# Residual stream moved from feature-major to token-major layout, with gate, output, mix and FFN projections as row-type products and deferred transposes back into the split operand tables

A Trainium2 kernel in Tile, reviewed for correctness before it was run.

## The reference

~~~python
import jax, jax.numpy as jnp
from jax import lax
import numpy as np
D_MODEL = 2048
BATCH = 1
SEQ = 256
DEPTH = 1
CHUNK = 64
HEAD_DIM = 128
N_HEADS_SB = 8
N_HEADS_CA = 8
W_SB = N_HEADS_SB * HEAD_DIM
W_CA = N_HEADS_CA * HEAD_DIM
LEFT_CHUNKS = 8
BAND = (LEFT_CHUNKS + 1) * CHUNK
REL_CLIP = 128
N_REL = REL_CLIP + CHUNK
Q_BLOCK = 128
D_FF = -(-8 * D_MODEL // (3 * 256)) * 256
D_PLE = 256
EPS = 1e-6
NEG = -1e30
IN_COLS = 3 * W_SB + 3 * W_CA + 2 * D_MODEL
kernel_name = "hybrid_stickbreak_chunkrel_block"
def rmsnorm(x, g):
    xf = x.astype(jnp.float32)
    y = xf * lax.rsqrt(jnp.mean(xf * xf, axis=-1, keepdims=True) + EPS)
    return (y * g.astype(jnp.float32)).astype(x.dtype)
def stick_breaking_attention(q, k, v):
    B, S, H, Dh = q.shape
    scale = Dh ** -0.5
    outs = []
    for qb in range(S // Q_BLOCK):
        t0 = qb * Q_BLOCK
        t1 = t0 + Q_BLOCK
        kb = k[:, :t1]
        vb = v[:, :t1]
        z = jnp.einsum('bqhd,bkhd->bhqk', q[:, t0:t1], kb).astype(jnp.float32) * scale
        past = jnp.arange(t1)[None, :] < jnp.arange(t0, t1)[:, None]
        log_keep = jnp.where(past, jax.nn.log_sigmoid(-z), 0.0)
        between = lax.cumsum(log_keep, axis=3, reverse=True) - log_keep
        a = jnp.where(past, jnp.exp(jax.nn.log_sigmoid(z) + between), 0.0)
        outs.append(jnp.einsum('bhqk,bkhd->bqhd', a.astype(v.dtype), vb))
    return jnp.concatenate(outs, axis=1)
def chunked_relpos_attention(q, k, v, rel_bias):
    B, S, H, Dh = q.shape
    nc = S // CHUNK
    pad = LEFT_CHUNKS * CHUNK
    scale = Dh ** -0.5
    kp = jnp.pad(k, ((0, 0), (pad, 0), (0, 0), (0, 0)))
    vp = jnp.pad(v, ((0, 0), (pad, 0), (0, 0), (0, 0)))
    qc = jnp.moveaxis(q.reshape(B, nc, CHUNK, H, Dh), 1, 0)
    s_loc = jnp.arange(BAND)[None, :]
    rel = s_loc - (jnp.arange(CHUNK)[:, None] + pad)
    rel_idx = jnp.clip(rel, -REL_CLIP, CHUNK - 1) + REL_CLIP
    bias = rel_bias.astype(jnp.float32)[:, rel_idx]
    def one_chunk(args):
        c, qblk = args
        start = c * CHUNK
        kb = lax.dynamic_slice_in_dim(kp, start, BAND, axis=1)
        vb = lax.dynamic_slice_in_dim(vp, start, BAND, axis=1)
        valid = (start + s_loc) >= pad
        z = jnp.einsum('bqhd,bkhd->bhqk', qblk, kb).astype(jnp.float32) * scale + bias
        w = jax.nn.softmax(jnp.where(valid, z, NEG), axis=-1)
        return jnp.einsum('bhqk,bkhd->bqhd', w.astype(v.dtype), vb)
    out = lax.map(one_chunk, (jnp.arange(nc), qc))
    return jnp.moveaxis(out, 0, 1).reshape(B, S, H, Dh)
def setup_inputs(seed: int = 0) -> dict:
    key = jax.random.key(seed)
    ks = jax.random.split(key, 16)
    f32 = jnp.float32
    def w(k, shape, fan_in):
        return jax.random.normal(k, shape, f32) * fan_in ** -0.5
    def gain(k, shape):
        return 1.0 + 0.05 * jax.random.normal(k, shape, f32)
    return {
        "x": jax.random.normal(ks[0], (BATCH, SEQ, D_MODEL), f32),
        "p": jax.random.normal(ks[1], (DEPTH, BATCH, SEQ, D_PLE), f32),
        "w_in": w(ks[2], (DEPTH, D_MODEL, IN_COLS), D_MODEL),
        "w_sb_out": w(ks[3], (DEPTH, W_SB, D_MODEL), W_SB),
        "w_ca_out": w(ks[4], (DEPTH, W_CA, D_MODEL), W_CA),
        "w_mix_out": w(ks[5], (DEPTH, D_MODEL, D_MODEL), D_MODEL),
        "rel_bias": 0.3 * jax.random.normal(ks[6], (DEPTH, N_HEADS_CA, N_REL), f32),
        "g_mix": gain(ks[7], (DEPTH, D_MODEL)),
        "g_ffn": gain(ks[8], (DEPTH, D_MODEL)),
        "g_ple": gain(ks[9], (DEPTH, D_MODEL)),
        "g_final": gain(ks[10], (D_MODEL,)),
        "w_ffn_in": w(ks[11], (DEPTH, D_MODEL, 2 * D_FF), D_MODEL),
        "w_ffn_out": w(ks[12], (DEPTH, D_FF, D_MODEL), D_FF),
        "w_ple_in": w(ks[13], (DEPTH, D_PLE, D_MODEL), D_PLE),
        "w_ple_gate": w(ks[14], (DEPTH, D_MODEL, D_MODEL), D_MODEL),
    }
def reference(x, p, w_in, w_sb_out, w_ca_out, w_mix_out, rel_bias, g_mix, g_ffn, g_ple, g_final,
              w_ffn_in, w_ffn_out, w_ple_in, w_ple_gate):
    B, S, _ = x.shape
    splits = [W_SB, 2 * W_SB, 3 * W_SB, 3 * W_SB + W_CA, 3 * W_SB + 2 * W_CA, 3 * W_SB + 3 * W_CA,
              3 * W_SB + 3 * W_CA + D_MODEL]
    for i in range(DEPTH):
        h = rmsnorm(x, g_mix[i])
        proj = h @ w_in[i]
        q_sb, k_sb, v_sb, q_ca, k_ca, v_ca, gate_sb, gate_ca = jnp.split(proj, splits, axis=-1)
        y_sb = stick_breaking_attention(q_sb.reshape(B, S, N_HEADS_SB, HEAD_DIM),
                                        k_sb.reshape(B, S, N_HEADS_SB, HEAD_DIM),
                                        v_sb.reshape(B, S, N_HEADS_SB, HEAD_DIM)).reshape(B, S, W_SB)
        y_ca = chunked_relpos_attention(q_ca.reshape(B, S, N_HEADS_CA, HEAD_DIM),
                                        k_ca.reshape(B, S, N_HEADS_CA, HEAD_DIM),
                                        v_ca.reshape(B, S, N_HEADS_CA, HEAD_DIM),
                                        rel_bias[i]).reshape(B, S, W_CA)
        merged = (jax.nn.sigmoid(gate_sb) * (y_sb @ w_sb_out[i])
                  + jax.nn.sigmoid(gate_ca) * (y_ca @ w_ca_out[i]))
        x = x + merged @ w_mix_out[i]
        h = rmsnorm(x, g_ffn[i])
        g_ff, u_ff = jnp.split(h @ w_ffn_in[i], 2, axis=-1)
        x = x + (jax.nn.silu(g_ff) * u_ff) @ w_ffn_out[i]
        h = rmsnorm(x, g_ple[i])
        x = x + jax.nn.sigmoid(h @ w_ple_gate[i]) * (p[i] @ w_ple_in[i])
    return rmsnorm(x, g_final)
_drawn_inputs = setup_inputs
def setup_inputs(seed=0):
    import zlib
    import numpy as np
    out = dict(_drawn_inputs(seed))
    spreads = {}
    factors = {'g_ple': 7.021}
    for name, (base, spread) in spreads.items():
        noise = np.random.default_rng([zlib.crc32(name.encode()), seed]).standard_normal(out[name].shape)
        drawn = base * np.exp(spread * noise) if base else spread * noise
        out[name] = __import__('jax').numpy.asarray(drawn.astype(out[name].dtype))
    for name, factor in factors.items():
        out[name] = (out[name] * factor).astype(out[name].dtype)
    return out
~~~

## The kernel before

This version passed the check below.

~~~python
from collections import deque
from contextlib import ExitStack
import concourse.bass as bass
import concourse.tile as tile
from concourse import mybir
from concourse.masks import make_identity
from concourse._compat import with_exitstack
F32 = mybir.dt.float32
F32R = mybir.dt.float32r
AF = mybir.ActivationFunctionType
ALU = mybir.AluOpType
AX = mybir.AxisListType
PSUM = bass.MemoryType.PSUM
P = 128
S = 256
NT = 2
D = 2048
KD = D // P
HEADS = 8
W = HEADS * P
D_FF = 5632
D_PLE = 256
CHUNK = 64
REL_CLIP = 128
N_REL = REL_CLIP + CHUNK
EPS = 1e-6
NEG = -1e30
SCALE = P**-0.5
NB = 512
FB = 256
FF_BLOCKS = [16, 16, 12]
LOAD_AHEAD = 5
SPLIT_AHEAD = 2
@with_exitstack
def block_kernel(ctx: ExitStack, tc: tile.TileContext, x, p, w_in, w_sb_out, w_ca_out, w_mix_out,
                 rel_bias, g_mix, g_ffn, g_ple, g_final, w_ffn_in, w_ffn_out, w_ple_in, w_ple_gate,
                 out):
    nc = tc.nc
    dma_w = nc.sync
    dma_x = nc.gpsimd
    xr = x[0].rearrange("(t p) d -> p t d", p=P)
    outr = out[0].rearrange("(t p) d -> p t d", p=P)
    cp = ctx.enter_context(tc.tile_pool(name="const", bufs=1))
    bp = ctx.enter_context(tc.tile_pool(name="big", bufs=1))
    wp = ctx.enter_context(tc.tile_pool(name="wts", bufs=1))
    dp = ctx.enter_context(tc.tile_pool(name="dram", bufs=1, space=bass.MemoryType.DRAM))
    ps_mm = ctx.enter_context(tc.tile_pool(name="ps_mm", bufs=4, space=PSUM))
    ps_ax = []
    def aux(name):
        return ps_ax[-1][0].tile([P, ps_ax[-1][1]], F32, tag="ax", name=name)
    nc.scalar.preload_act_table_set("natural_log_exp_and_others")
    def const(name, shape, dt=F32):
        return cp.tile(shape, dt, tag=name, name=name)
    const("fill", [P, 344])
    T1 = bp.tile([P, KD, 2, S], F32R, tag="T1", name="T1")
    T2 = bp.tile([P, KD, 2, S], F32R, tag="T2", name="T2")
    xT = bp.tile([P, KD, S], F32, tag="xT", name="xT")
    ident = const("ident", [P, P])
    make_identity(nc, ident)
    ones = const("ones", [P, P])
    nc.gpsimd.memset(ones, 1.0)
    mhalf = const("mhalf", [P, NT])
    nc.gpsimd.memset(mhalf, -0.5)
    pin_d = dp.tile([P, NT, D], F32, tag="pin_d", name="pin_d")
    ext_d = dp.tile([P, HEADS, 384], F32, tag="ext_d", name="ext_d")
    gT = const("gT", [P, 48])
    rbc = const("rbc", [P, S])
    rstd = {n: const(f"rstd_{n}", [P, NT]) for n in ("mix", "ffn", "ple")}
    sqs = const("sqs", [P, 2, S])
    def square_sum(kt, sq):
        if kt == 0:
            nc.gpsimd.tensor_copy(sqs, sq)
        else:
            nc.gpsimd.tensor_tensor(sqs, sqs, sq, ALU.add)
    def norm(n):
        both = sqs[:, 0, :]
        nc.gpsimd.tensor_tensor(both, both, sqs[:, 1, :], ALU.add)
        ps = aux("nps")
        for t in range(NT):
            nc.tensor.matmul(ps[:, t : t + 1], both[:, t * P : (t + 1) * P], ones[:, 0:1], start=True, stop=True)
        ms = const(f"ms_{n}", [P, NT])
        nc.vector.tensor_scalar(ms, ps[:, :NT], 1.0 / D, EPS, ALU.mult, ALU.add)
        return nc.gpsimd.tensor_tensor(rstd[n], ms, mhalf, ALU.pow)
    def broadcast_rstd(n, pool):
        dg = pool.tile([P, S], F32, tag="dg", name="dg")
        for t in range(NT):
            nc.vector.tensor_scalar(dg[:, t * P : (t + 1) * P], ident, rstd[n][:, t : t + 1], None, ALU.mult)
        ps = aux("rps")
        nc.tensor.matmul(ps[:, :S], ones, dg, start=True, stop=True)
        nc.vector.tensor_copy(rbc, ps[:, :S])
    pieces = []
    tasks = deque()
    done = set()
    def run_task():
        name, fn = tasks.popleft()
        fn()
        if name is not None:
            done.add(name)
    def group(kind, wsrc, n0, kts, lhs, post, needs=lambda kt: None, row0=0, keep=None):
        ncol, nk = (NB, 2) if kind == "row" else (FB, 4)
        g = dict(kind=kind, post=post, lhs=lhs, ps=None, keep=keep)
        kts = list(kts)
        for j in range(0, len(kts), nk):
            part = kts[j : j + nk]
            r = (row0 + j) * P
            pieces.append(dict(
                g=g, kts=part, ncol=ncol, first=j == 0, last=j + nk >= len(kts),
                src=wsrc[r : r + len(part) * P, n0 : n0 + ncol].rearrange("(k p) n -> p k n", p=P),
                needs=[k for k in (needs(kt) for kt in part) if k is not None],
            ))
    def load_x(kt, n):
        cs = slice(kt * P, (kt + n) * P)
        dma_w.dma_start(xt[:, :, cs], xr[:, :, cs])
    def load(pc):
        raw = wp.tile([P, 1024], F32, tag="raw", name="raw", bufs=5)
        pc["raw"] = raw
        n = len(pc["kts"]) * pc["ncol"]
        dst = raw[:, :n].rearrange("p (k n) -> p k n", n=pc["ncol"])
        at = state["loaded"]
        if at == 0:
            for k in range(2):
                if k:
                    load_x(k, 1)
                dma_w.dma_start(dst[:, k, :], pc["src"][:, k, :])
            return
        if at < KD // 2:
            load_x(2 * at, 2)
        dma_w.dma_start(dst, pc["src"])
    def split(pc):
        for k in pc["needs"]:
            while k not in done:
                run_task()
        n = len(pc["kts"]) * pc["ncol"]
        raw = pc.pop("raw")[:, :n]
        if pc["g"]["keep"] is None:
            hi = wp.tile([P, 1024], F32R, tag="hi", name="hi", bufs=3)[:, :n]
            lo = wp.tile([P, 1024], F32R, tag="lo", name="lo", bufs=3)[:, :n]
        else:
            hi, lo = (t[:, pc["kts"][0] * pc["ncol"] :][:, :n] for t in pc["g"]["keep"])
        m = n // 2 if pc is pieces[0] else n
        for c in range(0, n, m):
            nc.scalar.copy(hi[:, c : c + m], raw[:, c : c + m])
            nc.vector.tensor_tensor(lo[:, c : c + m], raw[:, c : c + m], hi.bitcast(F32)[:, c : c + m], ALU.subtract)
        pc["hi"] = hi.rearrange("p (k n) -> p k n", n=pc["ncol"])
        pc["lo"] = lo.rearrange("p (k n) -> p k n", n=pc["ncol"])
    def row_products(ps, lhs, kt, t, hi, lo, a, z):
        xh = lhs[:, kt, 0, t * P : (t + 1) * P]
        xl = lhs[:, kt, 1, t * P : (t + 1) * P]
        nc.tensor.matmul(ps, xh, hi, start=a, stop=False)
        nc.tensor.matmul(ps, xh, lo, start=False, stop=False)
        nc.tensor.matmul(ps, xl, hi, start=False, stop=z)
    def products(pc):
        g = pc["g"]
        if pc["first"]:
            g["ps"] = [ps_mm.tile([P, 512], F32, tag="mm", name=f"mm{t}") for t in range(2)]
        hi, lo, lhs = pc["hi"], pc["lo"], g["lhs"]
        for i, kt in enumerate(pc["kts"]):
            a, z = pc["first"] and i == 0, pc["last"] and i == len(pc["kts"]) - 1
            for t in range(1 if g["keep"] is not None else 2):
                ps = g["ps"][t]
                if g["kind"] == "row":
                    row_products(ps, lhs, kt, t, hi[:, i, :], lo[:, i, :], a, z)
                else:
                    f = slice(t * P, (t + 1) * P)
                    nc.tensor.matmul(ps, hi[:, i, f], lhs[:, kt, :, :].rearrange("p c s -> p (c s)"),
                                     start=a, stop=False)
                    nc.tensor.matmul(ps[:, :S], lo[:, i, f], lhs[:, kt, 0, :], start=False, stop=z)
        del pc["hi"], pc["lo"]
        if pc["last"]:
            g["post"](g["ps"])
            g["ps"] = None
    state = dict(loaded=0, split=0, at=0)
    def prefetch():
        while state["loaded"] < min(len(pieces), state["at"] + LOAD_AHEAD + 1):
            load(pieces[state["loaded"]])
            state["loaded"] += 1
        ahead = 1 if state["at"] < KD // 2 else SPLIT_AHEAD
        while state["split"] < min(len(pieces), state["at"] + ahead + 1):
            split(pieces[state["split"]])
            state["split"] += 1
    def flush(every=1):
        while state["at"] < len(pieces):
            pc = pieces[state["at"]]
            prefetch()
            products(pc)
            state["at"] += 1
            if tasks and state["at"] % every == 0:
                run_task()
    def halves(ps, pool):
        tm = pool.tile([P, S], F32, tag="tm", name="tm", bufs=2)
        nc.scalar.copy(tm, ps[:, S:])
        sm = pool.tile([P, S], F32, tag="sm", name="sm", bufs=2)
        nc.vector.tensor_tensor(sm, ps[:, :S], tm, ALU.add)
        return sm
    def put_split(dst, kt, src):
        nc.scalar.copy(dst[:, kt, 0, :], src)
        nc.vector.tensor_tensor(dst[:, kt, 1, :], src, dst.bitcast(F32)[:, kt, 0, :], ALU.subtract)
    def put_split_gain(dst, kt, src, gain):
        g = gT[:, gain + kt : gain + kt + 1]
        nc.scalar.activation(dst[:, kt, 0, :], src, AF.Identity, scale=g)
        nc.vector.scalar_tensor_tensor(dst[:, kt, 1, :], src, g, dst.bitcast(F32)[:, kt, 0, :],
                                       ALU.mult, ALU.subtract)
    mid_stack = ExitStack()
    mp = mid_stack.enter_context(tc.tile_pool(name="mid", bufs=2))
    start = ExitStack()
    ps_ax.append((start.enter_context(tc.tile_pool(name="ps_st", bufs=4, space=PSUM)), 512))
    sp = start.enter_context(tc.tile_pool(name="start", bufs=1))
    gm = sp.tile([KD, P], F32, tag="gm", name="gm")
    xt = sp.tile([P, NT, D], F32, tag="xt", name="xt")
    pt = sp.tile([P, NT, D_PLE], F32, tag="pt", name="pt")
    dma_x.dma_start(pt, p[0, 0].rearrange("(t p) d -> p t d", p=P))
    gr = sp.tile([2 * KD, P], F32, tag="gr", name="gr")
    for j, gv in enumerate((g_ffn, g_ple)):
        dma_x.dma_start(gr[KD * j : KD * j + KD, :], gv[0].rearrange("(k p) -> k p", p=P))
    pT = sp.tile([P, 2, 2, S], F32R, tag="pT", name="pT")
    def gains(src, c0, n):
        ps = aux("gps")
        nc.tensor.transpose(ps[:, :n], src, ident[:n, :n])
        nc.vector.tensor_copy(gT[:, c0 : c0 + n], ps[:, :n])
    def x_tiles(kt, ps):
        n = ps.shape[1]
        for k in range(n):
            for t in range(NT):
                nc.tensor.transpose(ps[:, k, t * P : (t + 1) * P], xt[:, t, (kt + k) * P : (kt + k + 1) * P], ident)
        for k in range(n):
            g = gT[:, kt + k : kt + k + 1]
            hi = T1[:, kt + k, 0, :]
            if k == 0:
                nc.scalar.activation(hi, ps[:, k, :], AF.Identity, scale=g)
            else:
                nc.vector.tensor_scalar(hi, ps[:, k, :], g, None, ALU.mult)
            nc.vector.scalar_tensor_tensor(T1[:, kt + k, 1, :], ps[:, k, :], g, hi.bitcast(F32),
                                           ALU.mult, ALU.subtract)
            done.add(("hmix", kt + k))
        nc.scalar.copy(xT[:, kt : kt + n, :], ps)
    def x_pair(kt):
        if kt == 0:
            for k in range(2):
                x_tiles(k, ps_mm.tile([P, 512], F32, tag="mm", name="xps")[:, :S].unsqueeze(1))
        else:
            x_tiles(kt, aux("xps").rearrange("p (k n) -> p k n", k=2))
        xk = xT[:, kt : kt + 2, :]
        sq = sp.tile([P, 2, S], F32, tag="sq", name="sq", bufs=2)
        nc.gpsimd.tensor_tensor(sq, xk, xk, ALU.mult)
        square_sum(kt, sq)
    def p_transposes():
        ps = aux("pps")[:, :512].rearrange("p (k s) -> p k s", k=2)
        for k in range(2):
            for t in range(NT):
                nc.tensor.transpose(ps[:, k, t * P : (t + 1) * P], pt[:, t, k * P : (k + 1) * P], ident)
        nc.scalar.copy(pT[:, :, 0, :], ps)
        nc.vector.tensor_tensor(pT[:, :, 1, :], ps, pT.bitcast(F32)[:, :, 0, :], ALU.subtract)
    started = {}
    def mix_norm():
        started["norm"] = norm("mix")
        broadcast_rstd("mix", sp)
    load_x(0, 1)
    dma_w.dma_start(gm, g_mix[0].rearrange("(k p) -> k p", p=P))
    gains(gm, 0, KD)
    for kt in range(0, KD, 2):
        tasks.append((None, lambda kt=kt: x_pair(kt)))
    tasks.append(("p", p_transposes))
    tasks.append((None, lambda: None))
    tasks.append((None, mix_norm))
    w2 = w_in[0]
    hneed = lambda kt: ("hmix", kt)
    def v_tile():
        return mp.tile([P, NT, NB], F32, tag="v", name="v")
    def scale_v(v, ps):
        for t in range(NT):
            nc.scalar.activation(v[:, t, :], ps[t], AF.Identity, scale=rstd["mix"][:, t : t + 1])
    def pin_post(c):
        def post(ps):
            if c == 0:
                while "v" not in done:
                    run_task()
            st = sp.tile([P, NT, NB], F32, tag="pst", name="pst", bufs=2)
            for t in range(NT):
                nc.scalar.copy(st[:, t, :], ps[t])
            dma_x.dma_start(pin_d[:, :, c * NB : (c + 1) * NB], st)
        return post
    v0 = v_tile()
    group("row", w2, 2 * W, range(KD), T1, lambda ps: tasks.append(("v", lambda: scale_v(v0, ps))), needs=hneed)
    for c in range(4):
        group("row", w_ple_in[0], c * NB, range(2), pT, pin_post(c), needs=lambda kt: "p")
    flush()
    gains(gr, KD, 2 * KD)
    while tasks:
        run_task()
    start.close()
    ps_ax.append((ctx.enter_context(tc.tile_pool(name="ps_ax", bufs=2, space=PSUM)), 1024))
    att = ExitStack()
    ap = att.enter_context(tc.tile_pool(name="att", bufs=2))
    onesr = ap.tile([P, P], F32R, tag="onesr", name="onesr", bufs=1)
    nc.gpsimd.tensor_copy(onesr, ones)
    below = ap.tile([P, P], F32R, tag="below", name="below", bufs=1)
    tri = ap.tile([P, P], F32, tag="e", name="tri", bufs=1)
    nc.gpsimd.affine_select(out=tri, in_=ones, compare_op=ALU.is_gt, fill=0.0, base=0,
                            pattern=[[-1, P]], channel_multiplier=1)
    nc.gpsimd.tensor_copy(below, tri)
    past = ap.tile([P, P], F32, tag="past", name="past", bufs=1)
    nc.gpsimd.affine_select(out=past, in_=ones, compare_op=ALU.is_gt, fill=0.0, base=0,
                            pattern=[[1, P]], channel_multiplier=-1)
    def strictly_past(a):
        for v in (a[:, :512].rearrange("p (b t s) -> p b t s", b=2, t=2)[:, :, 0, :],
                  a[:, 512:].rearrange("p (b s) -> p b s", b=2)):
            nc.vector.tensor_tensor(v, v, past.unsqueeze(1).to_broadcast((P, 2, P)), ALU.mult)
    ext = ap.tile([P, HEADS, 384], F32, tag="gates", name="ext", bufs=1)
    with tc.issue_after(started["norm"].ins):
        dma_x.dma_start(ext[:, :, 127 : 127 + N_REL], rel_bias[0:1].to_broadcast((P, HEADS, N_REL)))
        for c0, n, c in ((0, 127, 127), (127 + N_REL, 384 - 127 - N_REL, 126 + N_REL)):
            nc.gpsimd.tensor_copy(ext[:, :, c0 : c0 + n], ext[:, :, c : c + 1].to_broadcast((P, HEADS, n)))
        dma_x.dma_start(ext_d, ext)
    gates = ap.tile([P, 2, KD, S], F32, tag="gates", name="gates", bufs=1)
    def feat_post(dst, h0, sc, then):
        def post(ps):
            for f in range(2):
                sm = halves(ps[f], mp)
                if sc is None:
                    nc.vector.tensor_tensor(dst[:, h0 + f, :], sm, rbc, ALU.mult)
                else:
                    nc.vector.scalar_tensor_tensor(dst[:, h0 + f, :], sm, sc, rbc, ALU.mult, ALU.mult)
            if then is not None:
                then()
        return post
    def split_y(ps, kt):
        src = ps[:, :512].rearrange("p (k s) -> p k s", k=2)
        nc.scalar.copy(T2[:, kt : kt + 2, 0, :], src)
        nc.vector.tensor_tensor(T2[:, kt : kt + 2, 1, :], src, T2.bitcast(F32)[:, kt : kt + 2, 0, :], ALU.subtract)
        done.add(("y", kt))
        done.add(("y", kt + 1))
    def split_of(*srcs):
        sh = ap.tile([P, 6 * P], F32R, tag="sh", name="sh", bufs=1)
        sl = ap.tile([P, 6 * P], F32R, tag="sl", name="sl", bufs=1)
        c = 0
        for src in srcs:
            shape = list(src.shape[1:])
            n = shape[0] * shape[1] if len(shape) == 2 else shape[0]
            hi, lo = (t[:, c : c + n] for t in (sh, sl))
            hf = hi.bitcast(F32)
            if len(shape) == 2:
                hi, lo, hf = (t.rearrange("p (a b) -> p a b", a=shape[0]) for t in (hi, lo, hf))
            nc.scalar.copy(hi, src)
            nc.vector.tensor_tensor(lo, src, hf, ALU.subtract)
            c += n
        return sh, sl
    def three_products(ps, sh, sl, ws, xs, stop):
        nc.tensor.matmul(ps, sh[:, ws], sh[:, xs], start=True, stop=False)
        nc.tensor.matmul(ps, sh[:, ws], sl[:, xs], start=False, stop=False)
        nc.tensor.matmul(ps, sl[:, ws], sh[:, xs], start=False, stop=stop)
    def weighted_values(v, h, kt, a0, a1):
        sh, sl = split_of(v[:, 0, h * P : (h + 2) * P], a0)
        yp = aux("yp")
        for j in range(2):
            o = j * S
            three_products(yp[:, o : o + S], sh, sl, slice(j * P, (j + 1) * P), slice((j + 1) * S, (j + 2) * S), False)
            nc.tensor.matmul(yp[:, o + P : o + S], v[:, 1, (h + j) * P : (h + j + 1) * P], a1(j), start=False, stop=True)
        split_y(yp, kt)
    def sb_tasks(qT, kT, v, h0):
        st = {}
        N = 6 * P
        def s1(h):
            sh, sl = split_of(kT[:, h : h + 2, :P], qT[:, h : h + 2, :])
            zt = aux("zp")
            for j in range(2):
                three_products(zt[:, j * S : (j + 1) * S], sh, sl, slice(j * P, (j + 1) * P),
                               slice((j + 1) * S, (j + 2) * S), True)
                nc.tensor.matmul(zt[:, 512 + j * P : 512 + (j + 1) * P], kT[:, h + j, P:], qT[:, h + j, P:],
                                 start=True, stop=True)
            z = zt[:, :N]
            e = ap.tile([P, N], F32, tag="e", name="e", bufs=1)
            nc.scalar.activation(e, z, AF.Abs)
            nc.scalar.activation(e, e, AF.Exp, scale=-1.0)
            nc.scalar.activation(e, e, AF.Ln, bias=1.0)
            ls = ap.tile([P, N], F32, tag="ls", name="ls", bufs=1)
            nc.vector.scalar_tensor_tensor(ls, z, 0.0, e, ALU.min, ALU.subtract)
            nc.vector.scalar_tensor_tensor(e, z, 0.0, e, ALU.max, ALU.add)
            strictly_past(e)
            st[h] = ls, *split_of(e)
        def s2(h):
            ls, sh, sl = st[h]
            bt = aux("bt")
            later = bt[:, :512].rearrange("p (j t s) -> p j t s", j=2, t=2)[:, :, 1, :]
            nc.tensor.matmul(bt[:, :512], below, sh[:, :512], start=True, stop=False)
            nc.tensor.matmul(bt[:, :512], below, sl[:, :512], start=False, stop=False)
            nc.tensor.matmul(later, onesr, sh[:, 512:], start=False, stop=False)
            nc.tensor.matmul(later, onesr, sl[:, 512:], start=False, stop=True)
            nc.tensor.matmul(bt[:, 512:N], below, sh[:, 512:], start=True, stop=False)
            nc.tensor.matmul(bt[:, 512:N], below, sl[:, 512:], start=False, stop=True)
            nc.vector.tensor_tensor(ls, ls, bt[:, :N], ALU.subtract)
            nc.scalar.activation(ls, ls, AF.Exp)
            strictly_past(ls)
            st[h] = ls
        def s3(h):
            a = st.pop(h)
            weighted_values(v, h, h0 + h, a[:, :512], lambda j: a[:, 512 + j * P : 512 + (j + 1) * P])
        return s1, s2, s3
    def ca_tasks(qT, kT, v, h0):
        st = {}
        parts = ((1, slice(0, 256)), (0, slice(256, 384)))
        def s1(h):
            bias = ap.tile([P, 2, 256], F32, tag="bias", name="bias")
            for j in range(2):
                src = ext_d[:, h0 + h + j, :]
                dma_x.dma_start(bias[:, j, :], bass.AP(tensor=src.tensor, offset=src.offset + 127,
                                                       ap=[[HEADS * 384 - 1, P], [1, 256]]))
            nc.gpsimd.memset(bias[0:CHUNK, :, 256 - CHUNK :], NEG)
            sh, sl = split_of(qT[:, h : h + 2, P:], kT[:, h : h + 2, :])
            zt = aux("zp")
            for j in range(2):
                q, k = qT[:, h + j, :], kT[:, h + j, :]
                o = j * 512
                three_products(zt[:, o : o + S], sh, sl, slice(j * P, (j + 1) * P), slice((j + 1) * S, (j + 2) * S), True)
                nc.tensor.matmul(zt[:, o + 256 : o + 384], q[:, :P], k[:, :P], start=True, stop=True)
            z = zt.rearrange("p (j n) -> p j n", j=2)
            zs = ap.tile([P, 2, 384], F32, tag="ls", name="zs", bufs=1)
            mx = ap.tile([P, 2, 2], F32, tag="mx", name="mx")
            sm = ap.tile([P, 2, 2], F32, tag="sums", name="sums")
            for t, sl in parts:
                nc.vector.tensor_tensor(zs[:, :, sl], z[:, :, sl], bias[:, :, 0:256] if t else bias[:, :, 128:256], ALU.add)
                nc.vector.tensor_reduce(out=mx[:, t, :], in_=zs[:, :, sl], op=ALU.max, axis=AX.X, negate=True)
            for t, sl in parts:
                for j in range(2):
                    nc.scalar.activation(zs[:, j, sl], zs[:, j, sl], AF.Exp, bias=mx[:, t, j : j + 1],
                                         accum_out=sm[:, t, j : j + 1])
            nc.vector.reciprocal(sm, sm)
            for t, sl in parts:
                for j in range(2):
                    nc.vector.tensor_scalar(zs[:, j, sl], zs[:, j, sl], sm[:, t, j : j + 1], None, ALU.mult)
            st[h] = zs
        def s2(h):
            zs = st[h]
            tp = aux("wt")
            for j in range(2):
                for b, o in ((2, j * S), (0, j * S + P), (1, 512 + j * P)):
                    nc.tensor.transpose(tp[:, o : o + P], zs[:, j, b * P : (b + 1) * P], ident)
            a = ap.tile([P, 6 * P], F32, tag="e", name="a", bufs=1)
            nc.vector.tensor_copy(a, tp[:, : 6 * P])
            st[h] = a
        def s3(h):
            a = st.pop(h)
            weighted_values(v, h, HEADS + h0 + h, a[:, :512], lambda j: a[:, 512 + j * P : 512 + (j + 1) * P])
        return s1, s2, s3
    def push_attention(s1, s2, s3):
        for s, h in ((s1, 0), (s2, 0), (s3, 0), (s1, 2), (s2, 2), (s3, 2)):
            tasks.append((None, lambda s=s, h=h: s(h)))
    for mixer, make in ((0, sb_tasks), (1, ca_tasks)):
        for b in range(2):
            c0 = mixer * 3 * W + b * NB
            qT = mp.tile([P, 4, S], F32, tag="qT", name="qT")
            kT = mp.tile([P, 4, S], F32, tag="kT", name="kT")
            first = mixer == 0 and b == 0
            v = v0 if first else v_tile()
            if not first:
                group("row", w2, c0 + 2 * W, range(KD), T1, lambda ps, v=v: scale_v(v, ps), needs=hneed)
            for dst, off, sc in ((qT, 0, SCALE), (kT, W, None)):
                for j in range(2):
                    then = None
                    if off and j == 1:
                        then = lambda t=make(qT, kT, v, 4 * b): push_attention(*t)
                    group("feat", w2, c0 + off + j * FB, range(KD), T1, feat_post(dst, 2 * j, sc, then), needs=hneed)
            flush(4)
    def gate_post(m, j):
        def post(ps):
            for f in range(2):
                sm = halves(ps[f], mp)
                nc.vector.tensor_tensor(gates[:, m, 2 * j + f, :], sm, rbc, ALU.mult)
        return post
    for j in range(8):
        for m in range(2):
            group("feat", w2, 6 * W + m * D + j * FB, range(KD), T1, gate_post(m, j), needs=hneed)
    flush(4)
    def out_post(m, j):
        def post(ps):
            gt = gates[:, m, 2 * j : 2 * j + 2, :]
            nc.scalar.activation(gt, gt, AF.Sigmoid)
            for f in range(2):
                kt = 2 * j + f
                sm = halves(ps[f], mp)
                nc.vector.tensor_tensor(gates[:, m, kt, :], sm, gates[:, m, kt, :], ALU.mult)
            if m == 1:
                for kt in (2 * j, 2 * j + 1):
                    mg = gates[:, 0, kt, :]
                    nc.gpsimd.tensor_tensor(mg, mg, gates[:, 1, kt, :], ALU.add)
                    put_split(T1, kt, mg)
        return post
    for j in range(8):
        for m, wo in ((0, w_sb_out), (1, w_ca_out)):
            group("feat", wo[0], j * FB, range(8 * m, 8 * m + 8), T2, out_post(m, j),
                  needs=lambda kt: ("y", kt))
    flush(4)
    while tasks:
        run_task()
    att.close()
    mid_stack.close()
    lp = ctx.enter_context(tc.tile_pool(name="late", bufs=1))
    T3 = lp.tile([P, KD, 2, S], F32R, tag="T3", name="T3")
    x2 = lp.tile([P, NT, D], F32, tag="x2", name="x2")
    gf = lp.tile([P, D], F32, tag="gf", name="gf")
    dma_x.dma_start(gf, g_final.rearrange("(o d) -> o d", o=1).to_broadcast((P, D)))
    def norm_task(n):
        norm(n)
        if n == "ffn":
            tasks.append((None, lambda: broadcast_rstd(n, lp)))
    def residual_post(j, dst, gain, norm_of):
        def post(ps):
            for f in range(2):
                kt = 2 * j + f
                xk = xT[:, kt, :]
                nc.vector.tensor_tensor(xk, ps[f][:, :S], xk, ALU.add)
                nc.vector.tensor_tensor(xk, ps[f][:, S:], xk, ALU.add)
                if dst is not None:
                    put_split_gain(dst, kt, xk, gain)
            if dst is not None:
                sq = lp.tile([P, 2, S], F32, tag="tg", name="sq", bufs=2)
                nc.scalar.activation(sq, xT[:, 2 * j : 2 * j + 2, :], AF.Square)
                square_sum(2 * j, sq)
                if j == 7:
                    tasks.append((None, lambda: None))
                    tasks.append((None, lambda: norm_task(norm_of)))
        return post
    for j in range(8):
        group("feat", w_mix_out[0], j * FB, range(KD), T1, residual_post(j, T3, 16, "ffn"))
    flush()
    hold = {}
    def g_post(j):
        def post(ps):
            tg = lp.tile([P, 2, S], F32, tag="tg", name="tg", bufs=2)
            sg = lp.tile([P, 2, S], F32, tag="sg", name="sg", bufs=2)
            for f in range(2):
                sm = halves(ps[f], lp)
                nc.vector.tensor_tensor(tg[:, f, :], sm, rbc, ALU.mult)
            nc.scalar.activation(sg, tg, AF.Sigmoid)
            nc.gpsimd.tensor_tensor(tg, tg, sg, ALU.mult)
            hold[j] = tg
        return post
    def u_post(j, dst, kt0):
        def post(ps):
            tg = hold.pop(j)
            for f in range(2):
                sm = halves(ps[f], lp)
                nc.vector.tensor_tensor(sm, sm, rbc, ALU.mult)
                nc.vector.tensor_tensor(sm, sm, tg[:, f, :], ALU.mult)
                put_split(dst, kt0 + f, sm)
        return post
    k0 = 0
    for blk, nk in enumerate(FF_BLOCKS):
        dst = (T2, T1, T2)[blk]
        for i in range(0, nk, 2):
            j = (k0 + i) // 2
            group("feat", w_ffn_in[0], j * FB, range(KD), T3, g_post(j))
            group("feat", w_ffn_in[0], D_FF + j * FB, range(KD), T3, u_post(j, dst, i))
        last = blk == len(FF_BLOCKS) - 1
        for j in range(8):
            group("feat", w_ffn_out[0], j * FB, range(nk), dst,
                  residual_post(j, T1 if last else None, 32, "ple"), row0=k0)
        k0 += nk
    flush()
    pins = {}
    def x2_chunk(c):
        def fn():
            pi = pins[c] = lp.tile([P, NT, NB], F32, tag="pi", name="pi", bufs=2)
            dma_x.dma_start(pi, pin_d[:, :, c * NB : (c + 1) * NB])
            ps = aux("x2p")
            for t in range(NT):
                for k in range(4):
                    nc.tensor.transpose(ps[:, t * NB + k * P : t * NB + (k + 1) * P],
                                        xT[:, 4 * c + k, t * P : (t + 1) * P], ident)
            nc.scalar.copy(x2[:, :, c * NB : (c + 1) * NB], ps.rearrange("p (t n) -> p t n", t=2))
        return fn
    msq = const("msq", [P, NT, 5])
    rest = const("rest", [P, NT])
    rfin = const("rfin", [P, NT])
    def gated(ps, t, c0, n, q):
        cs = slice(c0, c0 + n)
        pi = pins[c0 // NB][:, t, c0 % NB : c0 % NB + n]
        xc = x2[:, t, cs]
        sg = lp.tile([P, NB], F32, tag="sg", name="sgr", bufs=2)[:, :n]
        nc.scalar.activation(sg, ps, AF.Sigmoid, scale=rstd["ple"][:, t : t + 1])
        nc.vector.tensor_tensor(sg, sg, pi, ALU.mult)
        nc.vector.tensor_tensor(xc, xc, sg, ALU.add)
        jk = lp.tile([P, NB], F32, tag="tg", name="jk", bufs=2)[:, :n]
        nc.vector.scalar_tensor_tensor(jk, xc, 1.0 / D, xc, ALU.mult, ALU.mult,
                                       accum_out=msq[:, t, q : q + 1])
    def with_gain(t, c0, n):
        xc = x2[:, t, c0 : c0 + n]
        nc.vector.tensor_tensor(xc, xc, gf[:, c0 : c0 + n], ALU.mult)
    def sum_rest(t, q):
        nc.vector.tensor_reduce(out=rest[:, t : t + 1], in_=msq[:, t, :q], op=ALU.add, axis=AX.X)
        nc.vector.tensor_scalar(rest[:, t : t + 1], rest[:, t : t + 1], EPS, None, ALU.add)
    def finish(t, q, n):
        r = rfin[:, t : t + 1]
        ms = rest[:, t : t + 1]
        nc.vector.tensor_tensor(ms, ms, msq[:, t, q : q + 1], ALU.add)
        nc.gpsimd.tensor_tensor(r, ms, mhalf[:, t : t + 1], ALU.pow)
        with_gain(t, D - n, n)
        for c in (0, 2, 1, 3):
            xc = x2[:, t, c * NB : (c + 1) * NB]
            if c == 2:
                nc.scalar.activation(xc, xc, AF.Identity, scale=r)
            else:
                nc.vector.tensor_scalar(xc, xc, r, None, ALU.mult)
            dma_w.dma_start(outr[:, t, c * NB : (c + 1) * NB], xc)
    def ple_post(c):
        def post(ps):
            for t in range(NT):
                gated(ps[t], t, c * NB, NB, c)
                with_gain(t, c * NB, NB)
        return post
    keep = [t.rearrange("p k c s -> p (k c s)") for t in (T2, T3)]
    def last_post(ps):
        sum_rest(0, 3)
        gated(ps[0], 0, 3 * NB, NB, 3)
        finish(0, 3, NB)
        hi, lo = (k.rearrange("p (k n) -> p k n", n=NB) for k in keep)
        for u in range(2):
            cs = slice(u * FB, (u + 1) * FB)
            po = ps[1] if u == 0 else ps_mm.tile([P, 512], F32, tag="mm", name="mml")
            for kt in range(KD):
                row_products(po[:, :FB], T1, kt, 1, hi[:, kt, cs], lo[:, kt, cs], kt == 0, kt == KD - 1)
            gated(po[:, :FB], 1, 3 * NB + u * FB, FB, 3 + u)
            if u == 0:
                with_gain(1, 3 * NB, FB)
                sum_rest(1, 4)
        finish(1, 4, FB)
    for c in range(4):
        tasks.append((None, x2_chunk(c)))
    for c in range(3):
        group("row", w_ple_gate[0], c * NB, range(KD), T1, ple_post(c))
    group("row", w_ple_gate[0], 3 * NB, range(KD), T1, last_post, keep=keep)
    flush()
_INS = ['x', 'p', 'w_in', 'w_sb_out', 'w_ca_out', 'w_mix_out', 'rel_bias', 'g_mix', 'g_ffn', 'g_ple',
        'g_final', 'w_ffn_in', 'w_ffn_out', 'w_ple_in', 'w_ple_gate']
def kernel(**inputs):
    import numpy as np
    import concourse.bacc as bacc
    from concourse.bass_utils import run_bass_kernel_spmd
    nc = bacc.Bacc("TRN2", target_bir_lowering=False, num_devices=1)
    arrays, args = {}, []
    for name in _INS:
        a = np.ascontiguousarray(inputs[name])
        arrays[f"in_{name}"] = a
        args.append(nc.dram_tensor(f"in_{name}", a.shape, mybir.dt.from_np(a.dtype), kind="ExternalInput").ap())
    args.append(nc.dram_tensor("out_0", (1, S, D), F32, kind="ExternalOutput").ap())
    with tile.TileContext(nc, schedule_with_timeline_sim=True) as tc:
        block_kernel(tc, *args)
    r = run_bass_kernel_spmd(nc, [arrays], core_ids=[0])
    return r.results[0]["out_0"]
~~~

## The change

The residual is kept as `x_` in `[P, NT, D]` for the whole kernel, so the projections after attention can run as "row" groups: activations stationary, 512 weight columns moving, token-major results. Normalisation then becomes a per-partition scale, and the square sums come from a ScalarE `Square` with `accum_out`. Results that feed another matmul are transposed four blocks at a time by `into_table`, which splits them into the hi/lo halves of T1, T2 or T3. `later` delays these transposes by a few weight pieces so TensorE does not wait on the epilogue, and the second layout copy of x at the end disappears.

~~~diff
--- before.py
+++ after.py
@@ -50,12 +50,12 @@
         return ps_ax[-1][0].tile([P, ps_ax[-1][1]], F32, tag="ax", name=name)
     nc.scalar.preload_act_table_set("natural_log_exp_and_others")
     def const(name, shape, dt=F32):
         return cp.tile(shape, dt, tag=name, name=name)
-    const("fill", [P, 344])
+    const("fill", [P, 832])
     T1 = bp.tile([P, KD, 2, S], F32R, tag="T1", name="T1")
     T2 = bp.tile([P, KD, 2, S], F32R, tag="T2", name="T2")
-    xT = bp.tile([P, KD, S], F32, tag="xT", name="xT")
+    x_ = bp.tile([P, NT, D], F32, tag="x", name="x")
     ident = const("ident", [P, P])
     make_identity(nc, ident)
     ones = const("ones", [P, P])
     nc.gpsimd.memset(ones, 1.0)
@@ -65,22 +65,16 @@
     ext_d = dp.tile([P, HEADS, 384], F32, tag="ext_d", name="ext_d")
     gT = const("gT", [P, 48])
     rbc = const("rbc", [P, S])
     rstd = {n: const(f"rstd_{n}", [P, NT]) for n in ("mix", "ffn", "ple")}
-    sqs = const("sqs", [P, 2, S])
-    def square_sum(kt, sq):
-        if kt == 0:
-            nc.gpsimd.tensor_copy(sqs, sq)
-        else:
-            nc.gpsimd.tensor_tensor(sqs, sqs, sq, ALU.add)
+    sums = {n: const(f"sum_{n}", [P, NT, 4]) for n in ("mix", "ffn", "ple")}
+    def square_sum(n, t, c, pool):
+        jk = pool.tile([P, NB], F32, tag="jk", name="jk", bufs=1)
+        nc.scalar.activation(jk, x_[:, t, c * NB : (c + 1) * NB], AF.Square, accum_out=sums[n][:, t, c : c + 1])
     def norm(n):
-        both = sqs[:, 0, :]
-        nc.gpsimd.tensor_tensor(both, both, sqs[:, 1, :], ALU.add)
-        ps = aux("nps")
-        for t in range(NT):
-            nc.tensor.matmul(ps[:, t : t + 1], both[:, t * P : (t + 1) * P], ones[:, 0:1], start=True, stop=True)
         ms = const(f"ms_{n}", [P, NT])
-        nc.vector.tensor_scalar(ms, ps[:, :NT], 1.0 / D, EPS, ALU.mult, ALU.add)
+        nc.vector.tensor_reduce(out=ms, in_=sums[n], op=ALU.add, axis=AX.X)
+        nc.vector.tensor_scalar(ms, ms, 1.0 / D, EPS, ALU.mult, ALU.add)
         return nc.gpsimd.tensor_tensor(rstd[n], ms, mhalf, ALU.pow)
     def broadcast_rstd(n, pool):
         dg = pool.tile([P, S], F32, tag="dg", name="dg")
         for t in range(NT):
@@ -109,9 +103,9 @@
                 needs=[k for k in (needs(kt) for kt in part) if k is not None],
             ))
     def load_x(kt, n):
         cs = slice(kt * P, (kt + n) * P)
-        dma_w.dma_start(xt[:, :, cs], xr[:, :, cs])
+        dma_w.dma_start(x_[:, :, cs], xr[:, :, cs])
     def load(pc):
         raw = wp.tile([P, 1024], F32, tag="raw", name="raw", bufs=5)
         pc["raw"] = raw
         n = len(pc["kts"]) * pc["ncol"]
@@ -177,10 +171,14 @@
         ahead = 1 if state["at"] < KD // 2 else SPLIT_AHEAD
         while state["split"] < min(len(pieces), state["at"] + ahead + 1):
             split(pieces[state["split"]])
             state["split"] += 1
-    def flush(every=1):
-        while state["at"] < len(pieces):
+    def later(fn, n=3):
+        for _ in range(n):
+            tasks.append((None, lambda: None))
+        tasks.append((None, fn))
+    def flush(every=1, until=None):
+        while state["at"] < len(pieces) and (until is None or until not in done):
             pc = pieces[state["at"]]
             prefetch()
             products(pc)
             state["at"] += 1
@@ -191,23 +189,32 @@
         nc.scalar.copy(tm, ps[:, S:])
         sm = pool.tile([P, S], F32, tag="sm", name="sm", bufs=2)
         nc.vector.tensor_tensor(sm, ps[:, :S], tm, ALU.add)
         return sm
-    def put_split(dst, kt, src):
-        nc.scalar.copy(dst[:, kt, 0, :], src)
-        nc.vector.tensor_tensor(dst[:, kt, 1, :], src, dst.bitcast(F32)[:, kt, 0, :], ALU.subtract)
-    def put_split_gain(dst, kt, src, gain):
-        g = gT[:, gain + kt : gain + kt + 1]
-        nc.scalar.activation(dst[:, kt, 0, :], src, AF.Identity, scale=g)
-        nc.vector.scalar_tensor_tensor(dst[:, kt, 1, :], src, g, dst.bitcast(F32)[:, kt, 0, :],
-                                       ALU.mult, ALU.subtract)
+    def into_table(dst, c, src, gain=None, key=None):
+        ps = aux("tp").rearrange("p (k s) -> p k s", k=4)
+        for k in range(4):
+            for t in range(NT):
+                nc.tensor.transpose(ps[:, k, t * P : (t + 1) * P], src[:, t, k * P : (k + 1) * P], ident)
+        ks = slice(4 * c, 4 * c + 4)
+        if gain is None:
+            nc.scalar.copy(dst[:, ks, 0, :], ps)
+            nc.vector.tensor_tensor(dst[:, ks, 1, :], ps, dst.bitcast(F32)[:, ks, 0, :], ALU.subtract)
+        else:
+            for k in range(4):
+                kt = 4 * c + k
+                g = gT[:, gain + kt : gain + kt + 1]
+                nc.scalar.activation(dst[:, kt, 0, :], ps[:, k, :], AF.Identity, scale=g)
+                nc.vector.scalar_tensor_tensor(dst[:, kt, 1, :], ps[:, k, :], g, dst.bitcast(F32)[:, kt, 0, :],
+                                               ALU.mult, ALU.subtract)
+        for k in range(4):
+            done.add((key, 4 * c + k))
     mid_stack = ExitStack()
     mp = mid_stack.enter_context(tc.tile_pool(name="mid", bufs=2))
     start = ExitStack()
     ps_ax.append((start.enter_context(tc.tile_pool(name="ps_st", bufs=4, space=PSUM)), 512))
     sp = start.enter_context(tc.tile_pool(name="start", bufs=1))
     gm = sp.tile([KD, P], F32, tag="gm", name="gm")
-    xt = sp.tile([P, NT, D], F32, tag="xt", name="xt")
     pt = sp.tile([P, NT, D_PLE], F32, tag="pt", name="pt")
     dma_x.dma_start(pt, p[0, 0].rearrange("(t p) d -> p t d", p=P))
     gr = sp.tile([2 * KD, P], F32, tag="gr", name="gr")
     for j, gv in enumerate((g_ffn, g_ple)):
@@ -220,9 +227,9 @@
     def x_tiles(kt, ps):
         n = ps.shape[1]
         for k in range(n):
             for t in range(NT):
-                nc.tensor.transpose(ps[:, k, t * P : (t + 1) * P], xt[:, t, (kt + k) * P : (kt + k + 1) * P], ident)
+                nc.tensor.transpose(ps[:, k, t * P : (t + 1) * P], x_[:, t, (kt + k) * P : (kt + k + 1) * P], ident)
         for k in range(n):
             g = gT[:, kt + k : kt + k + 1]
             hi = T1[:, kt + k, 0, :]
             if k == 0:
@@ -231,19 +238,17 @@
                 nc.vector.tensor_scalar(hi, ps[:, k, :], g, None, ALU.mult)
             nc.vector.scalar_tensor_tensor(T1[:, kt + k, 1, :], ps[:, k, :], g, hi.bitcast(F32),
                                            ALU.mult, ALU.subtract)
             done.add(("hmix", kt + k))
-        nc.scalar.copy(xT[:, kt : kt + n, :], ps)
     def x_pair(kt):
         if kt == 0:
             for k in range(2):
                 x_tiles(k, ps_mm.tile([P, 512], F32, tag="mm", name="xps")[:, :S].unsqueeze(1))
         else:
             x_tiles(kt, aux("xps").rearrange("p (k n) -> p k n", k=2))
-        xk = xT[:, kt : kt + 2, :]
-        sq = sp.tile([P, 2, S], F32, tag="sq", name="sq", bufs=2)
-        nc.gpsimd.tensor_tensor(sq, xk, xk, ALU.mult)
-        square_sum(kt, sq)
+        if kt % 4 == 2:
+            for t in range(NT):
+                square_sum("mix", t, kt // 4, sp)
     def p_transposes():
         ps = aux("pps")[:, :512].rearrange("p (k s) -> p k s", k=2)
         for k in range(2):
             for t in range(NT):
@@ -310,9 +315,9 @@
         dma_x.dma_start(ext[:, :, 127 : 127 + N_REL], rel_bias[0:1].to_broadcast((P, HEADS, N_REL)))
         for c0, n, c in ((0, 127, 127), (127 + N_REL, 384 - 127 - N_REL, 126 + N_REL)):
             nc.gpsimd.tensor_copy(ext[:, :, c0 : c0 + n], ext[:, :, c : c + 1].to_broadcast((P, HEADS, n)))
         dma_x.dma_start(ext_d, ext)
-    gates = ap.tile([P, 2, KD, S], F32, tag="gates", name="gates", bufs=1)
+    gates = ap.tile([P, NT, 2, D], F32, tag="gates", name="gates", bufs=1)
     def feat_post(dst, h0, sc, then):
         def post(ps):
             for f in range(2):
                 sm = halves(ps[f], mp)
@@ -459,132 +464,113 @@
                     if off and j == 1:
                         then = lambda t=make(qT, kT, v, 4 * b): push_attention(*t)
                     group("feat", w2, c0 + off + j * FB, range(KD), T1, feat_post(dst, 2 * j, sc, then), needs=hneed)
             flush(4)
-    def gate_post(m, j):
-        def post(ps):
-            for f in range(2):
-                sm = halves(ps[f], mp)
-                nc.vector.tensor_tensor(gates[:, m, 2 * j + f, :], sm, rbc, ALU.mult)
-        return post
-    for j in range(8):
+    def gate_post(m, c):
+        def post(ps):
+            for t in range(NT):
+                nc.scalar.activation(gates[:, t, m, c * NB : (c + 1) * NB], ps[t], AF.Identity,
+                                     scale=rstd["mix"][:, t : t + 1])
+        return post
+    for c in range(4):
         for m in range(2):
-            group("feat", w2, 6 * W + m * D + j * FB, range(KD), T1, gate_post(m, j), needs=hneed)
+            group("row", w2, 6 * W + m * D + c * NB, range(KD), T1, gate_post(m, c), needs=hneed)
     flush(4)
-    def out_post(m, j):
-        def post(ps):
-            gt = gates[:, m, 2 * j : 2 * j + 2, :]
+    def out_post(m, c):
+        def post(ps):
+            cs = slice(c * NB, (c + 1) * NB)
+            gt = gates[:, :, m, cs]
             nc.scalar.activation(gt, gt, AF.Sigmoid)
-            for f in range(2):
-                kt = 2 * j + f
-                sm = halves(ps[f], mp)
-                nc.vector.tensor_tensor(gates[:, m, kt, :], sm, gates[:, m, kt, :], ALU.mult)
+            for t in range(NT):
+                nc.vector.tensor_tensor(gates[:, t, m, cs], ps[t], gates[:, t, m, cs], ALU.mult)
             if m == 1:
-                for kt in (2 * j, 2 * j + 1):
-                    mg = gates[:, 0, kt, :]
-                    nc.gpsimd.tensor_tensor(mg, mg, gates[:, 1, kt, :], ALU.add)
-                    put_split(T1, kt, mg)
-        return post
-    for j in range(8):
+                mg = gates[:, :, 0, cs]
+                nc.vector.tensor_tensor(mg, mg, gt, ALU.add)
+                later(lambda: into_table(T1, c, mg, key="mg"))
+        return post
+    for c in range(4):
         for m, wo in ((0, w_sb_out), (1, w_ca_out)):
-            group("feat", wo[0], j * FB, range(8 * m, 8 * m + 8), T2, out_post(m, j),
+            group("row", wo[0], c * NB, range(8 * m, 8 * m + 8), T2, out_post(m, c),
                   needs=lambda kt: ("y", kt))
-    flush(4)
-    while tasks:
-        run_task()
+    flush()
+    late = {}
+    def residual_post(c, key, gain):
+        def post(ps):
+            cs = slice(c * NB, (c + 1) * NB)
+            for t in range(NT):
+                nc.vector.tensor_tensor(x_[:, t, cs], ps[t], x_[:, t, cs], ALU.add)
+            if key is not None:
+                for t in range(NT):
+                    square_sum(key, t, c, late["pool"])
+                if c == 3:
+                    norm(key)
+                dst = T1 if key == "ple" else late["T3"]
+                later(lambda: into_table(dst, c, x_[:, :, cs], gain, key))
+        return post
+    for c in range(4):
+        group("row", w_mix_out[0], c * NB, range(KD), T1, residual_post(c, "ffn", 16), needs=lambda kt: ("mg", kt))
+    flush(until=("mg", KD - 1))
     att.close()
     mid_stack.close()
     lp = ctx.enter_context(tc.tile_pool(name="late", bufs=1))
     T3 = lp.tile([P, KD, 2, S], F32R, tag="T3", name="T3")
-    x2 = lp.tile([P, NT, D], F32, tag="x2", name="x2")
+    late.update(pool=lp, T3=T3)
     gf = lp.tile([P, D], F32, tag="gf", name="gf")
     dma_x.dma_start(gf, g_final.rearrange("(o d) -> o d", o=1).to_broadcast((P, D)))
-    def norm_task(n):
-        norm(n)
-        if n == "ffn":
-            tasks.append((None, lambda: broadcast_rstd(n, lp)))
-    def residual_post(j, dst, gain, norm_of):
-        def post(ps):
-            for f in range(2):
-                kt = 2 * j + f
-                xk = xT[:, kt, :]
-                nc.vector.tensor_tensor(xk, ps[f][:, :S], xk, ALU.add)
-                nc.vector.tensor_tensor(xk, ps[f][:, S:], xk, ALU.add)
-                if dst is not None:
-                    put_split_gain(dst, kt, xk, gain)
-            if dst is not None:
-                sq = lp.tile([P, 2, S], F32, tag="tg", name="sq", bufs=2)
-                nc.scalar.activation(sq, xT[:, 2 * j : 2 * j + 2, :], AF.Square)
-                square_sum(2 * j, sq)
-                if j == 7:
-                    tasks.append((None, lambda: None))
-                    tasks.append((None, lambda: norm_task(norm_of)))
-        return post
-    for j in range(8):
-        group("feat", w_mix_out[0], j * FB, range(KD), T1, residual_post(j, T3, 16, "ffn"))
     flush()
     hold = {}
     def g_post(j):
         def post(ps):
-            tg = lp.tile([P, 2, S], F32, tag="tg", name="tg", bufs=2)
-            sg = lp.tile([P, 2, S], F32, tag="sg", name="sg", bufs=2)
-            for f in range(2):
-                sm = halves(ps[f], lp)
-                nc.vector.tensor_tensor(tg[:, f, :], sm, rbc, ALU.mult)
-            nc.scalar.activation(sg, tg, AF.Sigmoid)
-            nc.gpsimd.tensor_tensor(tg, tg, sg, ALU.mult)
-            hold[j] = tg
-        return post
-    def u_post(j, dst, kt0):
+            sg = lp.tile([P, NT, NB], F32, tag="sg", name="sg")
+            tg = hold[j] = lp.tile([P, NT, NB], F32, tag="tg", name="tg")
+            for t in range(NT):
+                r = rstd["ffn"][:, t : t + 1]
+                nc.scalar.activation(sg[:, t, :], ps[t], AF.Sigmoid, scale=r)
+                nc.vector.scalar_tensor_tensor(tg[:, t, :], ps[t], r, sg[:, t, :], ALU.mult, ALU.mult)
+        return post
+    def u_post(j, dst, c, key):
         def post(ps):
             tg = hold.pop(j)
-            for f in range(2):
-                sm = halves(ps[f], lp)
-                nc.vector.tensor_tensor(sm, sm, rbc, ALU.mult)
-                nc.vector.tensor_tensor(sm, sm, tg[:, f, :], ALU.mult)
-                put_split(dst, kt0 + f, sm)
+            h = lp.tile([P, NT, NB], F32, tag="h", name="h", bufs=2)
+            for t in range(NT):
+                r = rstd["ffn"][:, t : t + 1]
+                nc.vector.scalar_tensor_tensor(h[:, t, :], ps[t], r, tg[:, t, :], ALU.mult, ALU.mult)
+            later(lambda: into_table(dst, c, h, key=key))
         return post
     k0 = 0
     for blk, nk in enumerate(FF_BLOCKS):
-        dst = (T2, T1, T2)[blk]
-        for i in range(0, nk, 2):
-            j = (k0 + i) // 2
-            group("feat", w_ffn_in[0], j * FB, range(KD), T3, g_post(j))
-            group("feat", w_ffn_in[0], D_FF + j * FB, range(KD), T3, u_post(j, dst, i))
+        dst, key = (T2, T1, T2)[blk], f"h{blk}"
+        for c in range(nk // 4):
+            j = k0 // 4 + c
+            fneed = lambda kt: ("ffn", kt)
+            group("row", w_ffn_in[0], j * NB, range(KD), T3, g_post(j), needs=fneed)
+            group("row", w_ffn_in[0], D_FF + j * NB, range(KD), T3, u_post(j, dst, c, key), needs=fneed)
         last = blk == len(FF_BLOCKS) - 1
-        for j in range(8):
-            group("feat", w_ffn_out[0], j * FB, range(nk), dst,
-                  residual_post(j, T1 if last else None, 32, "ple"), row0=k0)
+        for c in range(4):
+            group("row", w_ffn_out[0], c * NB, range(nk), dst, residual_post(c, "ple" if last else None, 32),
+                  needs=lambda kt, key=key: (key, kt), row0=k0)
         k0 += nk
     flush()
     pins = {}
-    def x2_chunk(c):
-        def fn():
-            pi = pins[c] = lp.tile([P, NT, NB], F32, tag="pi", name="pi", bufs=2)
-            dma_x.dma_start(pi, pin_d[:, :, c * NB : (c + 1) * NB])
-            ps = aux("x2p")
-            for t in range(NT):
-                for k in range(4):
-                    nc.tensor.transpose(ps[:, t * NB + k * P : t * NB + (k + 1) * P],
-                                        xT[:, 4 * c + k, t * P : (t + 1) * P], ident)
-            nc.scalar.copy(x2[:, :, c * NB : (c + 1) * NB], ps.rearrange("p (t n) -> p t n", t=2))
-        return fn
+    def pin_load(c):
+        pi = pins[c] = lp.tile([P, NT, NB], F32, tag="h", name="pi", bufs=2)
+        dma_x.dma_start(pi, pin_d[:, :, c * NB : (c + 1) * NB])
     msq = const("msq", [P, NT, 5])
     rest = const("rest", [P, NT])
     rfin = const("rfin", [P, NT])
     def gated(ps, t, c0, n, q):
         cs = slice(c0, c0 + n)
         pi = pins[c0 // NB][:, t, c0 % NB : c0 % NB + n]
-        xc = x2[:, t, cs]
-        sg = lp.tile([P, NB], F32, tag="sg", name="sgr", bufs=2)[:, :n]
+        xc = x_[:, t, cs]
+        sg = lp.tile([P, NB], F32, tag="sgr", name="sgr", bufs=2)[:, :n]
         nc.scalar.activation(sg, ps, AF.Sigmoid, scale=rstd["ple"][:, t : t + 1])
         nc.vector.tensor_tensor(sg, sg, pi, ALU.mult)
         nc.vector.tensor_tensor(xc, xc, sg, ALU.add)
-        jk = lp.tile([P, NB], F32, tag="tg", name="jk", bufs=2)[:, :n]
+        jk = lp.tile([P, NB], F32, tag="jk", name="jk")[:, :n]
         nc.vector.scalar_tensor_tensor(jk, xc, 1.0 / D, xc, ALU.mult, ALU.mult,
                                        accum_out=msq[:, t, q : q + 1])
     def with_gain(t, c0, n):
-        xc = x2[:, t, c0 : c0 + n]
+        xc = x_[:, t, c0 : c0 + n]
         nc.vector.tensor_tensor(xc, xc, gf[:, c0 : c0 + n], ALU.mult)
     def sum_rest(t, q):
         nc.vector.tensor_reduce(out=rest[:, t : t + 1], in_=msq[:, t, :q], op=ALU.add, axis=AX.X)
         nc.vector.tensor_scalar(rest[:, t : t + 1], rest[:, t : t + 1], EPS, None, ALU.add)
@@ -594,9 +580,9 @@
         nc.vector.tensor_tensor(ms, ms, msq[:, t, q : q + 1], ALU.add)
         nc.gpsimd.tensor_tensor(r, ms, mhalf[:, t : t + 1], ALU.pow)
         with_gain(t, D - n, n)
         for c in (0, 2, 1, 3):
-            xc = x2[:, t, c * NB : (c + 1) * NB]
+            xc = x_[:, t, c * NB : (c + 1) * NB]
             if c == 2:
                 nc.scalar.activation(xc, xc, AF.Identity, scale=r)
             else:
                 nc.vector.tensor_scalar(xc, xc, r, None, ALU.mult)
@@ -605,8 +591,10 @@
         def post(ps):
             for t in range(NT):
                 gated(ps[t], t, c * NB, NB, c)
                 with_gain(t, c * NB, NB)
+            if c < 2:
+                pin_load(c + 2)
         return post
     keep = [t.rearrange("p k c s -> p (k c s)") for t in (T2, T3)]
     def last_post(ps):
         sum_rest(0, 3)
@@ -622,13 +610,14 @@
             if u == 0:
                 with_gain(1, 3 * NB, FB)
                 sum_rest(1, 4)
         finish(1, 4, FB)
-    for c in range(4):
-        tasks.append((None, x2_chunk(c)))
+    pin_load(0)
+    pin_load(1)
+    pneed = lambda kt: ("ple", kt)
     for c in range(3):
-        group("row", w_ple_gate[0], c * NB, range(KD), T1, ple_post(c))
-    group("row", w_ple_gate[0], 3 * NB, range(KD), T1, last_post, keep=keep)
+        group("row", w_ple_gate[0], c * NB, range(KD), T1, ple_post(c), needs=pneed)
+    group("row", w_ple_gate[0], 3 * NB, range(KD), T1, last_post, needs=pneed, keep=keep)
     flush()
 _INS = ['x', 'p', 'w_in', 'w_sb_out', 'w_ca_out', 'w_mix_out', 'rel_bias', 'g_mix', 'g_ffn', 'g_ple',
         'g_final', 'w_ffn_in', 'w_ffn_out', 'w_ple_in', 'w_ple_gate']
 def kernel(**inputs):
~~~

## The check

The check is the build for the chip, then a run in the instruction-level simulator with its race detector on. The run must end, and the outputs must be finite and agree with the reference within bounds. The ways it can end:

A. it passes
B. a data race: two accesses to the same memory (SBUF, PSUM or DRAM) that nothing orders, a PSUM bank conflict among them
C. a semaphore race: a wait that different increments can meet, or an increment or clear that is not ordered with a wait and can change what the wait sees
D. deadlock or hang: instructions wait on each other for ever, whether the build finds the cycle, the simulator stops, or the run times out
E. NaN or inf turns up in an output or on the way
F. wrong values: finite, but they differ from the reference by more than the check allows
G. a read of memory that was never written or still holds another tile's data, or an access out of bounds
H. the build refuses the kernel: no space, an operand or instruction that the hardware rules do not allow, or a check of the builder such as low-precision accumulation
I. the chip stops the program with an error

## The review, before the run

**Emission order of table writes and reads (highest risk).** Each table is now filled by a queued task, and a matmul emitted before its task would read old data. Every consumer group therefore carries `needs`, and `split` runs tasks until each key is in `done`.
- The queue must not run dry. At the last `u_post` of an FFN block (piece L), `later` pushes three empty tasks and the transpose.
- With nk=16, kts 12 and 13 lie in piece L+7, which is split during the prefetch of L+5. With nk=12, kts 8 and 9 lie in L+5, split at L+3. Both come after the post at L.
- The mix, `w_ffn_in` and `w_ple_gate` groups are appended only after a `flush()`, so their producers' posts have already run.

**Closing `att` and `mid` in the middle of a group.** `flush(until=("mg", KD - 1))` stops with the first mix group still open.
- One of the four tasks for c=3 runs after the last out piece. The transpose then runs after mix piece 2. At the latest, `needs` forces it in the prefetch of piece 4.
- The group has 8 pieces, so its post, which reads `late["pool"]` and `late["T3"]`, comes after `late.update(pool=lp, T3=T3)`.
- The queue is FIFO, so no attention task is left. The open group holds only `wp`, T1 and `ps_mm`.

**Table reuse.**
- T1 goes hmix, mg, h1, ple. T2 goes y, h0, h2, keep. T3 goes ffn, keep. Each rewrite is emitted after the last product on the previous contents.
- The deferred reads of `x_[:, :, cs]` precede the next write of `x_`, because the FFN and PLE groups need all 16 kts before their first post.

**Slots.**
- `h` has two buffers. The next `u_post` is 16 pieces later and the transpose about 3 later, so no third writer comes ahead of a reader.
- `tg` and `sg` have one buffer, in the order g(j), u(j), g(j+1).
- `pi` shares tag `h`. `pin_load(c + 2)` follows the reads of `pins[c]`.
- hi/lo have three buffers for pieces at..at+2, as before.

**SBUF.**
- const: 1376+2048 becomes 3328+96, the same 3424 bytes.
- `gates` is still 32768, and the mid+att peak is unchanged.
- late: 32768+8192+2048+4096+4096+8192+4096 = 63488, against about 78848 before. start also shrinks.

**PSUM.**
- `ps_mm` 4 banks plus `ps_ax` 2×2 makes 8.
- `into_table` uses 1024 fp32, two k blocks per bank. The old `x2_chunk` put eight transposes in the same footprint.
- ACT and DVE reads of one bank are ordered by Tile.

**Indices.**
- `j = k0 // 4 + c` gives 0..10, and 11×512 = 5632.
- `row0=k0` matches `4 * c + k` inside a block.
- Gate columns `6 * W + m * D + c * NB` are right.
- Gains at 16 and 32 match `gains(gr, KD, 2 * KD)`.
- `ps[:, k, t * P : ...]` receives the transpose of `src[:, t, k * P : ...]`, which is feature by token.
- Closures bind c, key and dst through function arguments. `later` inside `s2` is a local name only.

**Uninitialised reads.** `sums["mix"]` gets all eight columns (kt = 2, 6, 10, 14 for both t), and each chunk's x loads are emitted first. `accum_out` overwrites, as the existing Exp use on a fresh tile shows.

**Numerics.**
- Row and feat groups form the same three hi/lo products.
- The silu path, `(ps*r)*sigmoid(ps*r)` and then `(ps*r)*tg`, matches the reference.
- `mg` adds `gt` after both products are in place.
- The scaled `g_ple` needs fp32-class accuracy, and the hi/lo split keeps it.

**Least trusted place:** the early exit through `flush(until=...)`, followed by opening `lp` over memory just released, with posts that look up `late`. The piece counts above close it.

A 0.86, B 0.02, C 0.005, D 0.03, E 0.005, F 0.03, G 0.02, H 0.025, I 0.005
Forecast: A.

## The result

The version passed the check. It also gave the right result on a Trainium2 chip.

## Why

The check passed and the chip result was right. No run with a part left out is shown, so the reasons below are read from the code, and every slip described is not run.

**Table order.** `into_table` now runs as a queued task, so its place in the emitted program decides what a matmul reads. `later` pushes three empty tasks and then the transpose. `flush()` with `every=1` pops one task after each piece.

Take the last `u_post` of an FFN block, at piece L. Empty tasks go after L, L+1 and L+2, and the transpose follows L+3 unless something asks for it sooner.
- With nk=16, kts 12 and 13 are in piece L+7. The transpose has already been emitted.
- With nk=12, kts 8 and 9 are in piece L+5, which is split in the prefetch of L+3. There `while k not in done: run_task()` pulls the transpose slightly forward.

At this pace the products would come after the transpose even without `needs`. `needs` makes the order independent of the pace. With n=5 and no `needs`, the nk=12 transpose would follow L+5, and that piece would multiply what T2 held before.

**Closing pools inside an open group.** One empty task runs after the last out piece. The other two run after mix pieces 0 and 1, and the last `mg` transpose after mix piece 2. `flush(until=("mg", KD - 1))` then stops with five of eight pieces to go.
- The last read of `gates` is emitted before `att.close()`.
- The mix post, at piece 7, looks up `late["pool"]` and `late["T3"]` after `late.update(pool=lp, T3=T3)`.
- The open group holds `ps_mm` tiles, while `into_table` takes its PSUM from `ps_ax`, so neither waits on the other's slots.
- Had the first mix group been allowed to finish, its post would have found no `late["pool"]` while the kernel was being built.

**Tables and `x_` used again.** T1 holds hmix, mg, h1, ple in turn; T2 holds y, h0, h2 and then the kept weights; T3 holds ffn and then the kept weights. Each new content is emitted after the last product on the old one. Deferred transposes of `x_[:, :, cs]` precede the next write of that chunk, because the consuming groups need all 16 kts before their post.

**Slots.** `h` has two buffers, and its transposes come about four pieces after the post, against at least sixteen pieces between `u_post` calls. `pi` uses the same tag: `pin_load(c + 2)` stands after both `gated` calls of `ple_post(c)`. In code order, the read of `pins[0]` comes first and the load of `pins[2]` into that slot second. `tg` and `sg` have one buffer, and the posts come in the order g(j), u(j), g(j+1); u(j) reads `tg` alone of the two.

**Space.** The const pool trades `sqs` (2048 bytes) and a 1376-byte `fill` for `sums` (96) and a 3328-byte `fill`, 3424 bytes either way. `gates` remains 32768 bytes. The late pool falls from 78848 to 63488. PSUM is 4 + 2×2 = 8 banks.

**Numbers.** Row groups form hi·hi, hi·lo and lo·hi, the same three products as the feature groups. In the gate and FFN projections the norm factor moves from `rbc` to a per-partition scale, which fits because tokens are now on partitions. `sums["mix"]` is complete, since kt = 2, 6, 10, 14 cover chunks 0 to 3 for both t.

**Not settled.** The error margin and the run time are not shown. Whether `needs` was ever decisive for the result is not shown, nor is the purpose of the `fill` tile, which nothing writes or reads.

## On a chip

A simulator pass leaves open the real timing of the engines and the accuracy of the activation tables: the Trainium skill page "ScalarE: Activation LUTs" gives sigmoid a generation budget of 40 ULP, and nothing shown says how the simulator evaluates it. Here the reported chip run gave the right result, which answers the question for this version as far as that run goes.

## The review in hindsight

The forecast was right. The deciding step was counting the queue against the pieces. "The queue must not run dry" led to L+7 split at L+5 for nk=16, and L+5 split at L+3 for nk=12, both after the post at L. The same counting closed the place named as least trusted: the transpose runs "after mix piece 2", the post comes at the end of eight pieces, and `late.update` falls between them.

The count of the `h` slots and the byte sums for const, `gates` and late also hold when worked again.

One point could have been sharper. The review says that "a matmul emitted before its task would read old data" and rests the order on `needs`. With `every=1` and n=3 the transposes already precede the products that read them, so `needs` is mainly a guard against a change of pace. That does not alter the conclusion.

## What to carry to other kernels

When the writing of a table is moved from an epilogue into a deferred task, count in pieces when the task is emitted, and compare that with the first piece that reads each part of the table and with the next write of the task's own source. Then check that the reader forces the task, so that the order does not hang on the delay chosen. When a pool is closed while an accumulation group is open, list what the open group still holds and what its later epilogue will look up.
